# A change to a kernel

A Trainium2 kernel in raw Bass. Each change is traced through the code before it is run; then its result is given, and at the end why.

## The inputs

From the reference program:

~~~python
D_MODEL = 1024
BATCH = 1
SEQ = 1024
DEPTH = 1
N_BRANCH = 4
HEADS = 4
BRANCH_WIDTH = D_MODEL // 4
HEAD_DV = BRANCH_WIDTH // HEADS
RET_DK = HEAD_DV // 2
GLA_DK = HEAD_DV // 2
HGRN_DK = HEAD_DV
RWKV_N = HEAD_DV
RWKV_W_LORA = 64
RWKV_A_LORA = 64
RWKV_G_LORA = 128
GLA_GATE_LORA = 16
GLA_GATE_TEMP = 16.0
CHUNK = 64
RET_ROPE_BASE = 10000.0
RWKV_DECAY_SCALE = 0.6065306597126334
D_FF = 2816
FFN_CONV_WIDTH = 3
PLE_DIM = 256
LN_EPS = 1e-5
HEAD_EPS = 1e-6
RWKV_GN_EPS = 64e-5
ALPHA = (2.0 * DEPTH) ** 0.25
BETA = (8.0 * DEPTH) ** -0.25
RET_COLS = (HEADS * RET_DK, HEADS * RET_DK, BRANCH_WIDTH, BRANCH_WIDTH)
RWKV_COLS = (BRANCH_WIDTH, BRANCH_WIDTH, BRANCH_WIDTH, RWKV_W_LORA, RWKV_A_LORA, RWKV_G_LORA)
GLA_COLS = (HEADS * GLA_DK, HEADS * GLA_DK, BRANCH_WIDTH, GLA_GATE_LORA, BRANCH_WIDTH)
HGRN_COLS = (HEADS * HGRN_DK, HEADS * HGRN_DK, BRANCH_WIDTH, BRANCH_WIDTH)
N_IN = sum(GROUP_COLS)
_first_inputs = first_inputs
HEAD_DIM = 64
BLK = 128
def setup_inputs(seed=0):
    out = dict(first_inputs(seed))
    for name, value in second_inputs(seed + 1).items():
        if name != "x":
            out[name + "_2"] = value
    return out
def setup_inputs(seed=0):
    import zlib
    import numpy as np
    out = dict(_drawn_inputs(seed))
    spreads = {}
    factors = {'norm_mix_g_2': 8.0, 'pool_scale_2': 3.346, 'norm_mlp_g_2': 5.903}
    for name, (base, spread) in spreads.items():
        noise = np.random.default_rng([zlib.crc32(name.encode()), seed]).standard_normal(out[name].shape)
        drawn = base * np.exp(spread * noise) if base else spread * noise
        out[name] = jnp.asarray(drawn.astype(out[name].dtype))
    for name, factor in factors.items():
        out[name] = (out[name] * factor).astype(out[name].dtype)
    return out
~~~

## The kernel

This version passes the check below. Parts that the changes do not touch are left out, as marked.

~~~python
from contextlib import ExitStack
import numpy as np
from concourse import mybir
F32 = mybir.dt.float32
F32R = mybir.dt.float32r
I32 = mybir.dt.int32
ACT = mybir.ActivationFunctionType
ALU = mybir.AluOpType
AX = mybir.AxisListType.X
P = 128
T = 1024
D = 1024
KT = D // P
# ... lines 14 to 17 left out
FF = 2816
FF2 = 4096
NEG = -1e30
# ... lines 21 to 26 left out
KB = 1024
# ... lines 28 to 30 left out
OFF_LOW = 2 * KB
OFF_TAIL = OFF_LOW + 8 * KB
END = 229344
class Space:
    def __init__(self, nc, name, *stretches):
        self.nc, self.name, self.free = nc, name, [list(s) for s in stretches]
# ... lines 37 to 45 left out
class Signals(ExitStack):
    def __init__(self, nc, phase):
        super().__init__()
        self.nc, self.phase, self.made = nc, phase, {}
    def __getitem__(self, name):
        if name not in self.made:
            self.made[name] = self.nc.alloc_semaphore(f"{self.phase}_{name}")
# ... lines 53 to 61 left out
class Core:
    def __init__(self, nc):
        self.nc = nc
        at = nc.alloc_sbuf_tensor_at
        self.xh = at("x_hi", [P, KT, T], F32R, offset=OFF_XH)
        self.xl = at("x_lo", [P, KT, T], F32R, offset=OFF_XL)
        self.a = at("acc", [P, KT, T], F32, offset=OFF_A)
        self.wr = at("w_raw", [P, 2, KT, P], F32, offset=OFF_WR)
        self.wh = at("w_hi", [P, 2, KT, P], F32R, offset=OFF_WH)
        self.wl = at("w_lo", [P, 2, KT, P], F32R, offset=OFF_WL)
        self.gate = at("gate", [P, 2, T], F32, offset=OFF_LOW)
        self.stat, self.square = self.gate[:, 0, :], self.gate[:, 1, :]
        self.ps = nc.alloc_psum_tensor("psum", [P, 8, 512], F32)
# ... lines 75 to 83 left out
class Stores:
    def __init__(self, nc):
        self.sems, self.count = [nc.alloc_semaphore(f"gate_stored{s}") for s in range(2)], [0, 0]
# ... lines 87 to 90 left out
class Filler:
    def __init__(self, core, st, sig, ident, stores):
        self.c, self.st, self.sig, self.ident, self.stores = core, st, sig, ident, stores
        self.items, self.halves, self.ended = [], [], []
        self.at = self.k = self.taken = self.split = 0
        self.place = -1
    def product(self, src, dst, rows=P):
# ... lines 98 to 122 left out
    def chunks(self, pe, count, place=None):
        st, c = self.st, self.c
        self.place = self.place if place is None else place
        for i in range(count):
# ... lines 127 to 131 left out
            bank = c.ps[:, 6 + h, :]
# ... lines 133 to 157 left out
    def take(self, act, place):
        while self.taken < len(self.ended) and self.ended[self.taken] <= place:
            q = self.taken
            self.taken += 1
            n, h = q // 2, q % 2
            stored = self.items[n][3]
            self.st.done(act, self.halves[q])
            if h == 0 and stored:
                act.wait_ge(self.stores.sems[n % 2], 16 * stored)
            act.activation(self.c.gate[:, n % 2, half(h)], self.c.ps[:, 6 + h, :], ACT.Copy
                           ).then_inc(self.sig["g_taken"], 1)
            self.st.hi(act, self.halves[q])
# ... lines 170 to 173 left out
class Ahead:
    def __init__(self, sig, stores, made, pairs, free):
        self.sig, self.stores, self.made, self.pairs, self.free = sig, stores, made, pairs, free
# ... lines 177 to 181 left out
        for dst, src in self.pairs:
# ... lines 183 to 186 left out
class Ring:
    def __init__(self, core, sig, steps, pairs, fill, table):
        self.c, self.sig, self.steps, self.pairs, self.fill, self.table = core, sig, steps, pairs, fill, table
        self.place = {step: i for i, step in enumerate(steps)}
    def bank(self, name, unit):
        i = self.place[name, unit] % self.pairs
        return self.c.ps[:, 2 * i:2 * i + 2, :].rearrange("p a b -> p (a b)")
# ... lines 194 to 209 left out
def linear_mixer(nc, core, name, kind, mem, z, zv, zi, z_in, v_in, made, yh, yl, y0, k, stores, first_slot, lead, table_of,
# ... lines 211 to 233 left out
    scale = 1.0 / 16.0 if gla else 1.0
# ... lines 235 to 254 left out
    with ExitStack() as ctx:
        sig = ctx.enter_context(Signals(nc, name))
        st = Stream(core, sig, fetched=True, first=first_slot)
# ... lines 258 to 269 left out
        def later(x, L):
# ... lines 271 to 405 left out
        def _(act):
            def deviation(n):
                if ret:
                    fill.take(act, ring.place["mean", n])
                    act.wait_ge(sig["out_mean"], n + 1)
                    act.activation(sq, t0, ACT.Square).then_inc(sig["sq"], 1)
                b = ring.full_act(act, "var", n)
                act.wait_ge(sig["eps"], 1)
                if ret:
                    act.activation(t1, b[:, 0:H], ACT.Sqrt, bias=epst[:, 0:1]).then_inc(sig["out_var"], 1)
                    return
                act.activation(t1, b[:, 0:H], ACT.Ln, bias=epst[:, 0:1]).then_inc(sig["out_var"], 1)
                act.wait_ge(sig["out_var"], n + 1)
                act.activation(t1, t1, ACT.Exp, scale=-0.5).then_inc(sig["rstd"], 1)
# ... lines 420 to 502 left out
        def _(dve):
# ... lines 504 to 537 left out
            for n, (u, hf) in enumerate(units):
# ... lines 539 to 567 left out
                else:
# ... lines 569 to 582 left out
                    def take(i):
# ... lines 584 to 589 left out
                        if i < 7:
                            L = LEVELS[i]
# ... lines 592 to 597 left out
                        dve.sem_inc(sig["taken"], 1)
# ... lines 599 to 651 left out
        def _(pool):
# ... lines 653 to 663 left out
            for n, (u, hf) in enumerate(units):
# ... lines 665 to 688 left out
                else:
                    for i in range(7):
# ... lines 691 to 693 left out
                        L = LEVELS[i]
# ... lines 695 to 715 left out
def rwkv_mixer(nc, core, mem, z, yh, yl, y0, k, stores, first_slot, lead, table, fill_plan, ahead, next_in, cut):
# ... lines 717 to 722 left out
    at_, bt, kt, vt = (mem(n, [P, 4, P]) for n in ("a_tok", "b_tok", "k_tok", "v_tok"))
    l16, l32, l64 = (mem(n, [P, H])[:, :] for n in ("l16", "l32", "l64"))
    y, sq, sd, bv = (mem(n, [P, H])[:, :] for n in ("y", "sq", "sd", "bv"))
# ... lines 726 to 729 left out
    ident, heads, hmean, ones = (mem(n, [P, P]) for n in ("ident", "heads", "head_mean", "ones"))
# ... lines 731 to 765 left out
    with ExitStack() as ctx:
        sig = ctx.enter_context(Signals(nc, name))
        st = Stream(core, sig, fetched=True, first=first_slot)
# ... lines 769 to 939 left out
        def _(act):
# ... lines 941 to 957 left out
            for n, (u, hf) in enumerate(units):
# ... lines 959 to 980 left out
                act.activation(e3, e3, ACT.Exp, scale=-RWKV_DECAY).then_inc(sig["e3"], 1)
                c3 = j4v(c)
                act.activation(em[:, :], c3[:, :, P // 2 - 1], ACT.Exp, scale=-RWKV_DECAY).then_inc(sig["em"], 1)
                act.activation(ecm[:, :], ecm[:, :], ACT.Exp, scale=-RWKV_DECAY).then_inc(sig["ecm"], 1)
                act.activation(eend[:, :], c3[:, :, P - 1], ACT.Exp, scale=-RWKV_DECAY).then_inc(sig["eend"], 1)
# ... lines 986 to 999 left out
                act.activation(flat(jt[0:B, :, :]), b[0:B, :], ACT.Copy).then_inc(sig["out_TW64"], 1)
# ... lines 1001 to 1010 left out
        def _(dve):
            dve.memset(epst[:, 0:1], 1e-12).then_inc(sig["eps"], 1)
            dve.memset(epst[:, 1:2], 64e-5).then_inc(sig["eps"], 1)
# ... lines 1014 to 1021 left out
            def output(n):
                par = lambda i: pc[:, units[n][0], i:i + 1]
                need(dve, n, "out_mean", "sqy", "rsd")
                dve.tensor_tensor(y, y, sd, ALU.mult).then_inc(sig["yn"], 1)
# ... lines 1026 to 1176 left out
class Attention:
# ... lines 1178 to 1180 left out
    def __init__(self, core, st, sig, mem, more, qks, vs, scratch, gates, k, w, gate0):
        self.c, self.st, self.sig, self.qks, self.vs, self.scratch, self.gates, self.k = (
            core, st, sig, qks, vs, scratch, gates, k)
        self.w, self.gate0 = w, gate0
        self.ob, self.sb = mem("out", [P, 2, NC, 4, 66]), mem("scores", [P, 2, 4, 2 * P])
        self.bias, self.neg = mem("bias", [P, 2, 2, P]), mem("neg_max", [P, 2, 4])
# ... lines 1187 to 1193 left out
        self.halves = []
# ... lines 1195 to 1208 left out
    def sync(self, sp):
        sig, scratch = self.sig, self.scratch
        sp.dma_start(self.ident[:, :], self.k["ident"]).then_inc(sig["ident"], 16)
        for h in range(14):
            if h >= 2:
                sp.wait_ge(sig["scored"], 2 * min(h - 1, 12))
            if h < 12:
                sp.dma_start(self.bias[:, h % 2], self.k["att_bias"][:, h]).then_inc(sig[f"bias{h % 2}"], 16)
# ... lines 1217 to 1234 left out
    def half(self, pe, q, first=0, end=KT):
        st, c, i, h = self.st, self.c, q // 2, q % 2
# ... lines 1237 to 1264 left out
        sig = self.sig
# ... lines 1266 to 1313 left out
    def vector(self, dve):
        sig = self.sig
        for n, (g, h, hf) in enumerate(self.UNITS):
# ... lines 1317 to 1319 left out
            dve.wait_ge(sig[f"bias{head % 2}"], 16 * (head // 2 + 1))
# ... lines 1321 to 1359 left out
    def take(self, act, q):
        i, h = q // 2, q % 2
        self.st.done(act, self.halves[q])
        if q >= 4:
            act.wait_ge(self.sig[f"g_stored{q % 4}"], 16 * (q // 4))
        act.activation(self.c.gate[:, i % 2, half(h)], self.c.ps[:, 7, :], ACT.Copy).then_inc(self.sig["g_taken"], 1)
        if h == 0:
            self.st.fetch(act, i + 2)
        else:
            self.st.hi(act, self.halves[q])
        if q:
            self.store(act, q - 1)
    def scalar(self, act):
        sig = self.sig
# ... lines 1374 to 1381 left out
        for n, (g, h, hf) in enumerate(self.UNITS):
            act.wait_ge(sig["neg"], n + 1)
            c0 = P if g == 2 else 0
            for i in range(4):
                ins = act.activation(self.sb[:, n % 2, i, c0:2 * P], self.sb[:, n % 2, i, c0:2 * P], ACT.Exp,
                                     bias=self.neg[:, n % 2, i:i + 1], accum_out=self.ob[:, g % 2, 4 * hf + i, h, 65:66])
                ins.then_inc(sig["exp" if i == 3 else "exp_part"], 1)
# ... lines 1389 to 1400 left out
class Chain:
    def __init__(self, dve, sem, count=0):
        self.dve, self.sem, self.count = dve, sem, count
    def __call__(self, ins):
        self.count += 1
        ins.then_inc(self.sem, 1)
        self.dve.wait_ge(self.sem, self.count)
class Stream:
    def __init__(self, core, sig, fetched=False, first=0):
        self.c, self.sig, self.fetched, self.first = core, sig, fetched, first
        self.strips, self.ends, self.places, self.turns = [], [], [], [0] * 4
        self.sp_at = self.act_at = self.pool_at = self.pe_at = 0
    def strip(self, src, nk=KT, rows=P, width=P):
# ... lines 1414 to 1436 left out
    def bank(self, t, h=0):
        return self.c.ps[:, 2 * self.places[t][0] + h, :]
    def slot(self, t):
        return self.c.slot(self.places[t][0])
    def done(self, eng, t):
        eng.wait_ge(self.sig["mm"], t + 1)
    def taken(self, eng, t):
        s, n = self.places[t]
        eng.wait_ge(self.sig[f"out{s}"], n + 1)
    def out(self, ins, t):
        ins.then_inc(self.sig[f"out{self.places[t][0]}"], 1)
# ... lines 1448 to 1458 left out
    def hi(self, act, t=-1, n=None):
        while self.act_at < (n or len(self.strips)):
            i = self.act_at
            if i >= 2:
                if self.ends[i - 2] > t:
                    return
                act.wait_ge(self.sig["mm"], self.ends[i - 2] + 1)
            self.act_at += 1
            if i == 0 and self.fetched:
                act.sem_inc(self.sig["w_hi"], 1)
                continue
            act.wait_ge(self.sig[f"w_raw{self.place(i)}"], 16 * (i // 2 + 1))
            act.activation(self.view(self.c.wh, i), self.view(self.c.wr, i), ACT.Copy).then_inc(self.sig["w_hi"], 1)
# ... lines 1472 to 1491 left out
    def product(self, pe, t, i, x_hi, x_lo, col=0, halves=(0, 1), before=None):
# ... lines 1493 to 1510 left out
class Merge:
    def __init__(self, core, st, sig, raw, prod, branches, gates):
        self.c, self.st, self.sig, self.raw, self.prod, self.gates = core, st, sig, raw, prod, gates
        self.tiles, self.branches = [], branches
        self.n_added = lambda m: KT * (len(branches) - 2) + m + 1
# ... lines 1516 to 1524 left out
    def tensor(self, pe, n, before=None):
# ... lines 1526 to 1531 left out
        sig, st = self.sig, self.st
# ... lines 1533 to 1539 left out
        sig, st = self.sig, self.st
# ... lines 1541 to 1555 left out
class MixOut:
    EARLY = 6
    def __init__(self, core, st, sig, merge, mh, ml, w, residual=None):
        self.c, self.st, self.sig, self.merge, self.mh, self.ml, self.residual = core, st, sig, merge, mh, ml, residual
        self.tiles, self.w = {}, w
    def plan(self, h, m):
        i = self.st.strip(col_strip(self.w, m * P, 0))
        self.tiles[h, m] = (self.st.tile(i), i)
# ... lines 1564 to 1574 left out
    def split_hi(self, act, k):
# ... lines 1576 to 1578 left out
        act.activation(self.mh[:, k, :], self.c.a[:, k, :], ACT.Copy).then_inc(self.sig["m_hi"], 1)
# ... lines 1580 to 1603 left out
def half(h):
    return slice(512 * h, 512 * h + 512)
class Sums:
    def __init__(self, core, st, sig, name):
        self.c, self.st, self.sig, self.name, self.count = core, st, sig, name, 0
# ... lines 1609 to 1618 left out
class HalfNorm:
    def __init__(self, core, st, sig, name, sums, ones, eps, w, b, sq, rstd, rms=None):
        self.c, self.st, self.sig, self.name, self.sums = core, st, sig, name, sums
        self.ones, self.eps, self.w, self.b, self.sq, self.rstd, self.rms = ones, eps, w, b, sq, rstd, rms
        self.tm, self.tv, self.tr = {}, {}, {}
    def s(self, what):
        return self.sig[f"{self.name}_{what}"]
# ... lines 1626 to 1640 left out
        self.tensor_squares(pe, h, self.tr[h], "rms")
    def centre(self, dve, h):
        t = self.tm[h]
        self.st.done(dve, t)
        for k in range(KT):
            ins = dve.tensor_tensor(self.c.a[:, k, half(h)], self.c.a[:, k, half(h)], self.st.bank(t), ALU.subtract)
            if k < KT - 1:
                ins.then_inc(self.s("centred"), 1)
# ... lines 1649 to 1657 left out
    def add(self, dve, h, name, squared):
        x = self.sq[:, 0, half(h)]
        for k in range(1, KT):
            dve.wait_ge(self.s(squared), KT * h + k + 1)
# ... lines 1662 to 1664 left out
    def deviation(self, act, t, eps):
        self.st.done(act, t)
        self.st.out(act.activation(self.rstd[:, :], self.st.bank(t), ACT.Sqrt, bias=eps), t)
    def sd(self, act, h):
        if h:
            act.wait_ge(self.s("y" if self.rms else "scaled"), KT * h)
        self.deviation(act, self.tv[h], self.eps[:, 0:1])
    def scale(self, dve, h):
        self.st.taken(dve, self.tv[h])
        dve.reciprocal(self.rstd[:, :], self.rstd[:, :]).then_inc(self.s("rstd"), 1)
        dve.wait_ge(self.s("rstd"), h + 1)
        for k in range(KT):
            dst = self.c.a[:, k, half(h)]
            dve.tensor_tensor(dst, dst, self.rstd[:, :], ALU.mult).then_inc(self.s("scaled"), 1)
    def affine(self, act, h, ks):
        for k in ks:
# ... lines 1681 to 1685 left out
            if self.rms is None:
                act.activation(self.c.xh[:, k, half(h)], dst, ACT.Copy).then_inc(self.s("x_hi"), 1)
# ... lines 1688 to 1691 left out
    def rms_rstd(self, dve, h):
        self.st.taken(dve, self.tr[h])
        dve.reciprocal(self.rstd[:, :], self.rstd[:, :]).then_inc(self.s("rms_rstd"), 1)
        dve.wait_ge(self.s("rms_rstd"), h + 1)
        dve.wait_ge(self.s("affine"), KT * (h + 1))
    def rms_scale(self, dve, h, ks):
        g, _, y = self.rms
        for k in ks:
# ... lines 1700 to 1702 left out
            dve.scalar_tensor_tensor(out=y[:, k % 2, :], in0=self.c.a[:, k, half(h)], scalar=g[:, k:k + 1],
                                     in1=self.rstd[:, :], op0=ALU.mult, op1=ALU.mult).then_inc(self.s("y"), 1)
# ... lines 1705 to 1708 left out
    def rms_hi(self, act, h, ks):
        for k in ks:
            act.wait_ge(self.s("y"), KT * h + k + 1)
            act.activation(self.c.xh[:, k, half(h)], self.rms[2][:, k % 2, :], ACT.Copy).then_inc(self.s("x_hi"), 1)
    def x_lo(self, dve, h, ks):
        for k in ks:
            src = self.c.a[:, k, half(h)] if self.rms is None else self.rms[2][:, k % 2, :]
            dve.wait_ge(self.s("x_hi"), KT * h + k + 1)
# ... lines 1717 to 1720 left out
class Ple:
    def __init__(self, core, st, sig, raw, ph, pl, proj, gate, p_in, w_gate, w_proj):
        self.c, self.st, self.sig, self.p_in = core, st, sig, p_in
        self.raw, self.ph, self.pl, self.proj, self.gate = raw, ph, pl, proj, gate
        self.w_gate, self.w_proj = w_gate, w_proj
        self.proj_tiles, self.gate_tiles = [], []
# ... lines 1727 to 1735 left out
    def split_hi(self, act):
        act.wait_ge(self.sig["p"], 16)
        act.activation(self.ph[:, :, :], self.raw[:, :, :], ACT.Copy).then_inc(self.sig["p_hi"], 1)
# ... lines 1739 to 1770 left out
class Ffn:
    CHUNKS = ((0, 8), (8, 8), (16, 6))
    def __init__(self, core, st, sig, hh, hl, u, h, taps, carry, w_up, w_down):
        self.c, self.st, self.sig, self.hh, self.hl, self.u, self.h = core, st, sig, hh, hl, u, h
        self.taps, self.carry, self.w_up, self.w_down = taps, carry, w_up, w_down
        self.ups, self.downs = [], []
    def plan_up(self, c, j):
        st, (f0, n) = self.st, self.CHUNKS[min(c, 2)]
# ... lines 1779 to 1790 left out
    def cols(self, halves):
        return half(halves[0]) if len(halves) == 1 else slice(0, T)
    def psum(self, t, halves):
        return self.st.bank(t, halves[0]) if len(halves) == 1 else self.st.slot(t)
    def tensor_up(self, pe, g):
        f, j, halves, tu, iu, tv, iv = self.ups[g]
# ... lines 1797 to 1799 left out
        m, halves, t, i = self.downs[KT * c + m]
# ... lines 1801 to 1803 left out
    def scalar_up(self, act, g):
        f, j, halves, tu, iu, tv, iv = self.ups[g]
        cols, st = self.cols(halves), self.st
        st.hi(act, tu)
        st.done(act, tu)
        if halves == (0,):
            act.activation(self.carry[:, j, :], self.psum(tu, halves)[:, 510:512], ACT.Copy).then_inc(self.sig["carry"], 1)
# ... lines 1811 to 1816 left out
        act.activation(self.hh[:, j, cols], self.h[:, cols], ACT.Copy).then_inc(self.sig["h_hi"], 1)
    def vector_up(self, dve, g):
        f, j, halves, tu, iu, tv, iv = self.ups[g]
        cols, st, ps = self.cols(halves), self.st, self.psum(tu, halves)
# ... lines 1821 to 1841 left out
        f, j, halves, tu, iu, tv, iv = self.ups[g]
        cols = self.cols(halves)
# ... lines 1844 to 1849 left out
        m, halves, t, i = self.downs[KT * c + m]
# ... lines 1851 to 1853 left out
class Qkv:
    def __init__(self, core, st, sig, qks, vs, vt, ident, w):
        self.c, self.st, self.sig, self.qks, self.vs, self.vt, self.ident, self.w = core, st, sig, qks, vs, vt, ident, w
        self.qk_tiles, self.v_tiles, self.turned = {}, [], []
# ... lines 1858 to 1880 left out
    def ordered(self, g, dst, src, h=None):
# ... lines 1882 to 1890 left out
        dst, src = self.ordered(g, self.qks[g][:, n % 4, :], self.st.bank(t, h), h)
# ... lines 1892 to 1898 left out
        dst, src = self.ordered(n // 2, self.vt[:, n % 2, :], self.st.slot(t))
# ... lines 1900 to 1905 left out
class FirstNorm:
    def __init__(self, core, st, sig, raw, sq, total, ones, eps, w, b, rstd, warm):
        self.c, self.st, self.sig, self.raw, self.sq, self.total = core, st, sig, raw, sq, total
        self.ones, self.eps, self.w, self.b, self.rstd, self.warm = ones, eps, w, b, rstd, warm
        self.tm, self.tv = {}, {}
# ... lines 1911 to 1929 left out
    def centre(self, dve, h):
        t = self.tm[h]
        self.st.done(dve, t)
        for k in range(KT):
            ins = dve.tensor_tensor(self.raw[:, k, half(h)], self.raw[:, k, half(h)], self.st.bank(t), ALU.subtract)
            if k < KT - 1:
                ins.then_inc(self.sig["centred"], 1)
# ... lines 1937 to 1962 left out
    def deviation(self, act, h):
        t, r = self.tv[h], self.rstd[:, half(h)]
        self.st.done(act, t)
        self.st.out(act.activation(r, self.st.bank(t), ACT.Ln, bias=self.eps[:, 0:1]), t)
        self.st.taken(act, t)
        act.activation(r, r, ACT.Exp, scale=-0.5).then_inc(self.sig["rstd"], 1)
    def scale(self, dve, h, k):
        x = self.raw[:, k, half(h)]
        dve.scalar_tensor_tensor(out=x, in0=x, scalar=self.w[:, k:k + 1], in1=self.rstd[:, half(h)], op0=ALU.mult,
                                 op1=ALU.mult).then_inc(self.sig["scaled"], 1)
    def hi(self, act, h, k):
        x, bias = self.raw[:, k, half(h)], self.b[:, k:k + 1]
        act.wait_ge(self.sig["scaled"], KT * h + k + 1)
        if k % 2:
            act.activation(x, x, ACT.Identity, bias=bias).then_inc(self.sig["biased"], 1)
            act.wait_ge(self.sig["biased"], KT // 2 * h + k // 2 + 1)
            act.activation(self.c.xh[:, k, half(h)], x, ACT.Copy).then_inc(self.sig["x_hi"], 1)
        else:
            act.activation(self.c.xh[:, k, half(h)], x, ACT.Identity, bias=bias).then_inc(self.sig["x_hi"], 1)
    def lo_even(self, dve, h, k):
        dve.wait_ge(self.sig["x_hi"], KT * h + k + 1)
# ... lines 1984 to 1986 left out
    def lo_odd(self, pool, h, k):
        pool.wait_ge(self.sig["x_hi"], KT * h + k + 1)
# ... lines 1989 to 1992 left out
def first_group(nc, core, a, k, z, ahead):
    at_ = nc.alloc_sbuf_tensor_at
    raw, sq = (at_(n, [P, KT, T], F32, offset=OFF_S + 32 * KB * i) for i, n in enumerate(("x_in", "x_sq")))
    mem = Space(nc, "first", (OFF_T, END))
    total, rstd, ones = mem("sum", [P, T]), mem("rstd", [P, T]), mem("ones", [P, P])
    w, b, mu, om, carry = (mem(n, [P, KT]) for n in ("w", "b", "mu", "one_mu", "carry"))
    eps, warm = mem("eps", [P, 1]), mem("warm", [P, 1])
    with ExitStack() as ctx:
        sig = ctx.enter_context(Signals(nc, "first"))
        st = Stream(core, sig)
        norm = FirstNorm(core, st, sig, raw, sq, total, ones[:, :], eps, w, b, rstd, warm)
        strips = [(h, j) for h in range(2) for j in range(KT)]
        tiles = {}
# ... lines 2006 to 2028 left out
        def mix(act, h, j):
            t = tiles[h, j][0]
            st.done(act, t)
            act.activation(z[:, j, half(h)], st.bank(t, h), ACT.Copy, scale=om[:, j:j + 1]).then_inc(sig["mixed"], 1)
# ... lines 2033 to 2035 left out
        def _(sp):
            sp.dma_start(ones[:, :], k["mean"]).then_inc(sig["ones"], 16)
# ... lines 2038 to 2044 left out
        def _(pe):
            pe.wait_ge(sig["ones"], 16)
# ... lines 2047 to 2056 left out
        def _(act):
            act.wait_ge(sig["eps"], 1)
            act.activation(warm[:, :], eps[:, :], ACT.Ln).then_inc(sig["warm"], 1)
# ... lines 2060 to 2084 left out
        def _(dve):
            dve.memset(eps[:, :], 1e-5).then_inc(sig["eps"], 1)
# ... lines 2087 to 2095 left out
            def scales(h, between):
                dve.wait_ge(sig["rstd"], h + 1)
# ... lines 2098 to 2123 left out
def middle_group(nc, core, a, k, branches, gates, stores, qks, vs, residual, ahead, first):
    at_ = nc.alloc_sbuf_tensor_at
# ... lines 2126 to 2138 left out
    ones, taps, carry = mem("ones", [P, P]), mem("taps", [P, 3, FF // P]), mem("carry", [P, 6, 2])
    w1, b1, w2, b2, g2 = (mem(n, [P, KT]) for n in ("mix_w", "mix_b", "ffn_w", "ffn_b", "rms_g"))
    eps, eps_rms, rstd = mem("eps", [P, 1]), mem("eps_rms", [P, 1]), mem("rstd", [P, T // 2])
    NCONST = 16 * 8
    with ExitStack() as ctx:
        sig = ctx.enter_context(Signals(nc, "mid"))
        sig.made.update((f"gate_stored{s}", sem) for s, sem in enumerate(stores.sems))
        st = Stream(core, sig, fetched=True, first=first)
# ... lines 2147 to 2158 left out
        early, later = range(KT // 2), range(KT // 2, KT)
# ... lines 2160 to 2272 left out
        def _(act):
# ... lines 2274 to 2285 left out
            act.wait_ge(sig["eps"], 2)
# ... lines 2287 to 2363 left out
        def _(dve):
            dve.memset(eps[:, :], 1e-5).then_inc(sig["eps"], 1)
            dve.memset(eps_rms[:, :], 1e-6).then_inc(sig["eps"], 1)
# ... lines 2367 to 2455 left out
class AttentionMerge:
    def __init__(self, core, st, sig, mem, turn_mem, att, ah, al, k):
        self.c, self.st, self.sig, self.att, self.ah, self.al = core, st, sig, att, ah, al
        self.groups = mem("groups", [P, NC, 3, 4 * 66])
        self.w, self.r = mem("weights", [P, 3, NC, 4]), mem("sums", [P, 3, NC, 4])
        self.acc, self.tmp = turn_mem("merged", [P, NC, 256]), turn_mem("term", [P, NC, 256])
        self.tiles = []
# ... lines 2463 to 2468 left out
    def vector(self, dve):
        sig, w, r, acc, tmp = self.sig, self.w, self.r, self.acc, self.tmp
# ... lines 2471 to 2478 left out
        for g in range(3):
            ins = dve.tensor_tensor(w[:, g], m[g], top, ALU.subtract)
            if g < 2:
                link(ins)
        ins.then_inc(sig["diff"], 1)
# ... lines 2484 to 2498 left out
    def weigh(self, act):
        act.wait_ge(self.sig["diff"], 1)
        act.activation(self.w[:, :, :, :], self.w[:, :, :, :], ACT.Exp).then_inc(self.sig["e"], 1)
# ... lines 2502 to 2509 left out
    def hi(self, act, h):
        t = self.tiles[h]
        self.st.done(act, t)
        act.activation(self.ah[:, h, :], self.st.slot(t), ACT.Copy).then_inc(self.sig["a_hi"], 1)
# ... lines 2514 to 2517 left out
class Pool:
    ORDER = [2 * g + s for g in reversed(range(4)) for s in range(2)]
    def __init__(self, core, st, sig, att, pz, ph, pl, fix, wg, sc, w):
        self.c, self.st, self.sig, self.att, self.pz, self.ph, self.pl = core, st, sig, att, pz, ph, pl
        self.fix, self.wg, self.sc, self.w = fix, wg, sc, w
        self.ins, self.outs = [], []
    def plan_in(self, n):
        i = self.st.strip(col_strip(self.w, 3 * ATT_W, self.ORDER[n], width=PG), KT, P, PG)
        self.ins.append((self.st.tile(i), i))
# ... lines 2527 to 2533 left out
    def take(self, act, n):
        t = self.ins[n][0]
        self.st.hi(act, t)
        self.st.done(act, t)
        self.st.out(act.activation(self.pz[:, self.ORDER[n], :], self.st.slot(t)[0:PG, :], ACT.Copy), t)
# ... lines 2539 to 2544 left out
        src, d, b = pz[:, tile, :], 1, 0
# ... lines 2546 to 2554 left out
    def tensor_mix(self, pe, o):
# ... lines 2556 to 2558 left out
        for h in range(2):
            for kk in range(2):
                last = pe.matmul(self.st.bank(t, h)[0:PG, :], self.wg[:, 2 * g + kk, (o % 2) * PG:(o % 2) * PG + PG],
                                 self.pz[:, 2 * g + kk, half(h)], start=(kk == 0), stop=(kk == 1))
        last.then_inc(self.sig["mm"], 1)
    def hi(self, act, o):
        t = self.outs[o]
        self.st.hi(act, t)
        self.st.done(act, t)
        act.activation(self.ph[0:PG, o, :], self.st.slot(t)[0:PG, :], ACT.Copy, scale=self.sc[:, o:o + 1]
                       ).then_inc(self.sig["p_hi"], 1)
    def lo(self, dve, o):
        t = self.outs[o]
        dve.wait_ge(self.sig["p_hi"], o + 1)
        self.st.out(dve.scalar_tensor_tensor(out=self.pl[0:PG, o, :], in0=self.st.slot(t)[0:PG, :],
# ... lines 2574 to 2583 stand in the diff
        self.tiles[h] = self.st.tile()
    def start(self, pool):
        pool.memset(self.c.stat, 0.0).then_inc(self.s("sum"), 1)
    def square(self, act, t, m, h):
        n = self.squares
        self.squares += 1
        self.st.taken(act, t)
# ... lines 2591 to 2593 left out
    def add(self, pool, h):
        n = self.adds
        self.adds += 1
        pool.wait_ge(self.s("sq"), n + 1)
        pool.wait_ge(self.s("sum"), n + 1)
        dst = self.c.stat[:, half(h)]
        pool.tensor_tensor(dst, dst, self.c.square[:, half(n % 2)], ALU.add).then_inc(self.s("sum"), 1)
# ... lines 2601 to 2634 stand in the diff
    def store(self, sp, h, out):
        for k in range(KT):
            sp.wait_ge(self.s("y"), KT * h + k + 1)
            sp.dma_start(out[k * P:k * P + P, half(h)], self.c.a[:, k, half(h)]).then_inc(self.s("stored"), 16)
class Mlp:
    CHUNKS = FF2 // (KT * P)
    def __init__(self, core, st, sig, hh, hl, relu, h, w_in, w_out):
        self.c, self.st, self.sig, self.hh, self.hl, self.relu, self.h = core, st, sig, hh, hl, relu, h
        self.w_in, self.w_out = w_in, w_out
        self.ins, self.outs = [], []
    def plan_in(self, c, j, halves=(0, 1)):
        i = self.st.strip(col_strip(self.w_in, (KT * c + j) * P, 0))
        self.ins.append((j, halves, self.st.tile(i), i))
    def plan_out(self, c, m, halves=(0, 1)):
        i = self.st.strip(col_strip(self.w_out, m * P, 0, rows=D, row0=c * D))
        self.outs.append((m, halves, self.st.tile(i), i, len(self.ins) - KT))
    def cols(self, halves):
        return half(halves[0]) if len(halves) == 1 else slice(0, T)
    def psum(self, t, halves):
        return self.st.bank(t, halves[0]) if len(halves) == 1 else self.st.slot(t)
    def tensor_in(self, pe, g, before=None):
        j, halves, t, i = self.ins[g]
        self.st.product(pe, t, i, *x_parts(self.c), halves=halves, before=before)
    def tensor_out(self, pe, n):
# ... lines 2659 to 2684 stand in the diff
        cols = self.cols(halves)
        self.st.lo(pool, t)
        pool.wait_ge(self.sig["h_hi"], g + 1)
        pool.tensor_tensor(self.hl[:, j, cols], self.h[:, g % 2, cols], self.hh[:, j, cols].bitcast(F32), ALU.subtract
                           ).then_inc(self.sig["h_lo"], 1)
    def add(self, dve, n):
        m, halves, t, i, g0 = self.outs[n]
        self.st.done(dve, t)
        dst = self.c.a[:, m, self.cols(halves)]
        self.st.out(dve.tensor_tensor(dst, dst, self.psum(t, halves), ALU.add), t)
def second_group(nc, core, a, k, out, gates, qks, vs, residual, gate0, first):
    at_ = nc.alloc_sbuf_tensor_at
    att_mem, att_more = Space(nc, "att", (OFF_A, OFF_A + 32 * KB)), Space(nc, "att", (OFF_T + 8 * KB, OFF_T + 16 * KB))
    a_mem, turn_mem = Space(nc, "beside", (OFF_A, OFF_A + 32 * KB)), Space(nc, "beside", (OFF_S + 48 * KB, OFF_T))
    ah, al = (at_(n, [P, 2, T], F32R, offset=OFF_S + 8 * KB * i) for i, n in enumerate(("a_hi", "a_lo")))
    pz = at_("pool_z", [PG, 8, T], F32, offset=OFF_S + 16 * KB)
    ph, pl = (at_(n, [PG, 8, T], F32R, offset=OFF_XH + 32 * KB * i) for i, n in enumerate(("pool_hi", "pool_lo")))
    raw = at_("merge2_raw", [P, 4, T], F32, offset=OFF_T)
# ... lines 2703 to 2709 stand in the diff
    scratch = nc.dram_tensor("attention", (T, 3, 4 * 66), F32, kind="Internal").ap()
    NCONST = 16 * 6
    with ExitStack() as ctx:
        sig = ctx.enter_context(Signals(nc, "second"))
        st = Stream(core, sig, fetched=True, first=first)
        att = Attention(core, st, sig, att_mem, att_more, qks, vs, scratch, gates, k, a["w_in_2"], gate0)
        am = AttentionMerge(core, st, sig, a_mem, turn_mem, att, ah, al, k)
        pool_ = Pool(core, st, sig, att, pz, ph, pl, fix, wg, sc, a["w_in_2"])
        merge = Merge(core, st, sig, raw, core.gate,
# ... lines 2719 to 2725 stand in the diff
        att.plan()
        for n in range(8):
            pool_.plan_in(n)
            if n == 5:
# ... lines 2730 to 2735 left out
        for h in range(2):
            for m in range(KT):
                mix.plan(h, m)
                if (h, m) == (1, 1):
                    rms.plan(0)
        for h in range(2):
            for j in range(KT):
                mlp.plan_in(0, j, (h,))
                if (h, j) == (0, 1):
                    rms.plan(1)
        for c in range(LAST):
            if c:
                for j in range(KT):
                    mlp.plan_in(c, j)
            for m in range(KT):
                mlp.plan_out(c, m)
        for h in range(2):
            for j in range(KT):
                mlp.plan_in(LAST, j, (h,))
                if (h, j) == (1, 1):
                    last.plan(0)
# ... lines 2757 to 2762 stand in the diff
        @block.sync
        def _(sp):
            att.sync(sp)
            for dst, src in ((sc, a["pool_scale_2"]), (ones, k["mean"]), (g_mlp, a["norm_mlp_g_2"]),
# ... lines 2767 to 2816 left out
        def _(act):
# ... lines 2818 to 2822 left out
            for n in range(8):
                pool_.take(act, n)
# ... lines 2825 to 2841 left out
                mix.split_hi(act, m)
            act.wait_ge(sig["eps"], 1)
            for h in range(2):
                for m in range(KT):
# ... lines 2846 to 2889 stand in the diff
            att.vector(dve)
            am.vector(dve)
            dve.wait_ge(sig["consts"], NCONST)
            att.all_stored(dve)
# ... lines 2894 to 2902 left out
            for q in range(KT, 2 * KT + 1):
                merge.vector(dve, q)
            for m in range(mix.EARLY, KT):
                mix.split_lo(dve, m)
# ... lines 2907 to 2923 stand in the diff
                        mlp.square(dve, IN0 + KT * (c - 1) + j)
                for m in range(KT):
                    mlp.add(dve, KT * c + m)
# ... lines 2927 to 2939 stand in the diff
            att.gpsimd(pool)
            for n in range(8):
                st.lo(pool, pool_.ins[n][0])
            for t, n, m, *_ in merge.tiles:
# ... lines 2944 to 2947 left out
            rms.start(pool)
            for h in range(2):
                for m in range(KT):
                    st.lo(pool, mix.t(h, m))
                    rms.add(pool, h)
            for g in range(2 * KT):
                mlp.lo(pool, g)
                if g == 2:
                    st.done(pool, rms.tiles[1])
# ... lines 2957 to 2969 left out
def constants():
# ... lines 2971 to 2979 left out
    bias = np.full((P, 12, 2, P), NEG)
# ... lines 2981 to 3021 left out
def program(nc, a, out):
    core = Core(nc)
# ... lines 3024 to 3028 left out
    gates = nc.dram_tensor("gates", (4 * D, T), F32, kind="Internal").ap()
# ... lines 3030 to 3105 left out
    residual = nc.dram_tensor("residual", (D, T), F32, kind="Internal").ap()
# ... lines 3107 to 3147 left out
~~~

## The check

Each version is built for the chip and then run in the instruction-level simulator with its race detector on. The run must end, and the outputs must be finite and agree with the reference within bounds. A version can fail by a data race, a semaphore race, a deadlock, NaN or inf, wrong values, a read of memory that it has not written, or a refusal by the build. The simulator fills memory that was never written with NaN and refuses most reads of bytes that still belong to an earlier tile.

## Change 1, to the kernel above

~~~diff
--- before.py
+++ after.py
@@ -2574,10 +2574,16 @@
                                              scalar=self.sc[:, o:o + 1], in1=self.ph[0:PG, o, :].bitcast(F32),
                                              op0=ALU.mult, op1=ALU.subtract), t)
 class Rms:
-    def __init__(self, core, st, sig, name, ones, eps, g, rstd, y=None):
+    def __init__(self, core, st, sig, name, ones, eps, g, rstd=None):
         self.c, self.st, self.sig, self.name = core, st, sig, name
-        self.ones, self.eps, self.g, self.rstd, self.y = ones, eps, g, rstd, y
-        self.tiles, self.squares, self.adds = {}, 0, 0
+        self.ones, self.eps, self.g, self.rstd = ones, eps, g, rstd
+        self.tiles, self.squares, self.adds, self.later = {}, 0, 0, {}
+    def use(self, h, root, y0, y1):
+        self.later[h] = [self.st.bank(t, h) for t in (root, y0, y1)]
+    def root(self, h):
+        return self.later[h][0] if self.later else self.rstd[:, :]
+    def y(self, h, k):
+        return self.later[h][1 + k % 2]
     def s(self, what):
         return self.sig[f"{self.name}_{what}"]
     def plan(self, h):
@@ -2601,34 +2607,33 @@
     def tensor(self, pe, h):
         pe.wait_ge(self.s("sum"), 1 + KT * (h + 1))
         self.st.sum(pe, self.tiles[h], self.ones, [self.c.stat[:, half(h)]])
-    def sd(self, act, h):
-        t = self.tiles[h]
-        if h:
+    def deviation(self, act, h):
+        t, r = self.tiles[h], self.root(h)
+        if h and not self.later:
             act.wait_ge(self.s("y"), KT)
         self.st.done(act, t)
-        self.st.out(act.activation(self.rstd[:, :], self.st.bank(t), ACT.Sqrt, bias=self.eps), t)
-    def reciprocal(self, dve, h):
-        self.st.taken(dve, self.tiles[h])
-        dve.reciprocal(self.rstd[:, :], self.rstd[:, :]).then_inc(self.s("rstd"), 1)
+        self.st.out(act.activation(r, self.st.bank(t), ACT.Ln, bias=self.eps), t)
+        self.st.taken(act, t)
+        act.activation(r, r, ACT.Exp, scale=-0.5).then_inc(self.s("rstd"), 1)
+    def scale(self, dve, h, ks):
         dve.wait_ge(self.s("rstd"), h + 1)
-    def scale(self, dve, h, ks):
         for k in ks:
             src, n = self.c.a[:, k, half(h)], KT * h + k
-            if self.y is not None and n >= 2:
+            if self.later and n >= 2:
                 dve.wait_ge(self.s("x_lo"), n - 1)
-            dve.scalar_tensor_tensor(out=src if self.y is None else self.y[:, k % 2, :], in0=src, scalar=self.g[:, k:k + 1],
-                                     in1=self.rstd[:, :], op0=ALU.mult, op1=ALU.mult).then_inc(self.s("y"), 1)
-            if self.y is not None and k:
+            dve.scalar_tensor_tensor(out=self.y(h, k) if self.later else src, in0=src, scalar=self.g[:, k:k + 1],
+                                     in1=self.root(h), op0=ALU.mult, op1=ALU.mult).then_inc(self.s("y"), 1)
+            if self.later and k:
                 self.lo(dve, h, k - 1)
-        if self.y is not None and k == KT - 1:
+        if self.later and k == KT - 1:
             self.lo(dve, h, k)
     def hi(self, act, h, ks):
         for k in ks:
             act.wait_ge(self.s("y"), KT * h + k + 1)
-            act.activation(self.c.xh[:, k, half(h)], self.y[:, k % 2, :], ACT.Copy).then_inc(self.s("x_hi"), 1)
+            act.activation(self.c.xh[:, k, half(h)], self.y(h, k), ACT.Copy).then_inc(self.s("x_hi"), 1)
     def lo(self, dve, h, k):
         dve.wait_ge(self.s("x_hi"), KT * h + k + 1)
-        dve.tensor_tensor(self.c.xl[:, k, half(h)], self.y[:, k % 2, :], self.c.xh[:, k, half(h)].bitcast(F32),
+        dve.tensor_tensor(self.c.xl[:, k, half(h)], self.y(h, k), self.c.xh[:, k, half(h)].bitcast(F32),
                           ALU.subtract).then_inc(self.s("x_lo"), 1)
     def done(self, eng, h, k):
         eng.wait_ge(self.s("x_lo"), KT * h + k + 1)
@@ -2659,26 +2664,22 @@
         m, halves, t, i, g0 = self.outs[n]
         self.st.product(pe, t, i, lambda k: self.hh[:, k, :], lambda k: self.hl[:, k, :], halves=halves,
                         before=lambda k: pe.wait_ge(self.sig["h_lo"], g0 + k + 1))
-    def take(self, act, g):
-        j, halves, t, i = self.ins[g]
-        cols = self.cols(halves)
-        self.st.hi(act, t)
-        self.st.done(act, t)
-        if g >= 2:
-            act.wait_ge(self.sig["squared"], g - 1)
-        self.st.out(act.activation(self.relu[:, g % 2, cols], self.psum(t, halves), ACT.Relu), t)
     def square(self, dve, g):
         j, halves, t, i = self.ins[g]
         cols = self.cols(halves)
-        self.st.taken(dve, t)
+        dve.wait_ge(self.sig["relu"], g + 1)
         if g >= 2:
             dve.wait_ge(self.sig["h_lo"], g - 1)
-        r = self.relu[:, g % 2, cols]
-        dve.tensor_tensor(self.h[:, g % 2, cols], r, r, ALU.mult).then_inc(self.sig["squared"], 1)
+        self.st.out(dve.tensor_tensor(self.h[:, g % 2, cols], self.psum(t, halves), self.relu[:, g % 2, cols], ALU.mult), t)
     def hi(self, act, g):
         j, halves, t, i = self.ins[g]
         cols = self.cols(halves)
-        act.wait_ge(self.sig["squared"], g + 1)
+        self.st.done(act, t)
+        if g >= 2:
+            self.st.taken(act, self.ins[g - 2][2])
+        act.activation(self.relu[:, g % 2, cols], self.psum(t, halves), ACT.Relu).then_inc(self.sig["relu"], 1)
+        self.st.hi(act, t)
+        self.st.taken(act, t)
         act.activation(self.hh[:, j, cols], self.h[:, g % 2, cols], ACT.Copy).then_inc(self.sig["h_hi"], 1)
     def lo(self, pool, g):
         j, halves, t, i = self.ins[g]
@@ -2703,7 +2704,7 @@
     mh, ml = (at_(n, [P, KT, T], F32R, offset=OFF_S + 32 * KB * i) for i, n in enumerate(("m2_hi", "m2_lo")))
     hh, hl = (at_(n, [P, KT, T], F32R, offset=OFF_S + 32 * KB * i) for i, n in enumerate(("mlp_h_hi", "mlp_h_lo")))
     relu, h_ = (at_(n, [P, 2, T], F32, offset=OFF_T + 8 * KB * i) for i, n in enumerate(("mlp_relu", "mlp_h")))
-    rstd, y = at_("mlp_rstd", [P, T // 2], F32, offset=OFF_TAIL), at_("mlp_y", [P, 2, T // 2], F32, offset=OFF_TAIL + 2 * KB)
+    rstd = at_("out_rstd", [P, T // 2], F32, offset=OFF_TAIL)
     mem = Space(nc, "second", (OFF_T + 16 * KB, END))
     wg, sc, fix = mem("w_grp", [PG, 8, 2 * PG]), mem("scale", [PG, 8]), mem("fix", [PG, 4, 16])
     ones, g_mlp, g_out, eps = mem("ones", [P, P]), mem("mlp_g", [P, KT]), mem("out_g", [P, KT]), mem("eps", [P, 1])
@@ -2719,7 +2720,7 @@
                       [(a["w_att_out_2"], lambda kt: ah[:, kt, :], lambda kt: al[:, kt, :], P),
                        (a["w_pool_out_2"], lambda kt: ph[0:PG, kt, :], lambda kt: pl[0:PG, kt, :], PG)], gates)
         mix = MixOut(core, st, sig, merge, mh, ml, a["w_out_2"], residual)
-        rms = Rms(core, st, sig, "mlp", ones[:, :], eps[:, 0:1], g_mlp, rstd, y)
+        rms = Rms(core, st, sig, "mlp", ones[:, :], eps[:, 0:1], g_mlp)
         mlp = Mlp(core, st, sig, hh, hl, relu, h_, a["w_mlp_in_2"], a["w_mlp_out_2"])
         last = Rms(core, st, sig, "out", ones[:, :], eps[:, 0:1], g_out, rstd)
         LAST = mlp.CHUNKS - 1
@@ -2757,6 +2758,8 @@
             for m in range(KT):
                 mlp.plan_out(LAST, m, (h,))
         last.plan(1)
+        for h in range(2):
+            rms.use(h, *(mlp.ins[KT * h + j][2] for j in range(1, 4)))
         IN0, INL = 2 * KT, (LAST + 1) * KT
         st.sp_at = att.COUNT + 2
         block = ctx.enter_context(nc.Block())
@@ -2846,44 +2849,32 @@
                     st.hi(act, mix.t(h, m))
                     rms.square(act, mix.t(h, m), m, h)
                     if (h, m) == (1, 2):
-                        rms.sd(act, 0)
+                        rms.deviation(act, 0)
                     if h and m >= 4:
                         rms.hi(act, 0, range(2 * m - 8, 2 * m - 6))
             for h in range(2):
                 for j in range(KT):
-                    g = KT * h + j
-                    mlp.take(act, g)
-                    if g:
-                        mlp.hi(act, g - 1)
-                    if (h, j) == (0, 2):
-                        rms.sd(act, 1)
-                    if h == 0 and j >= 4:
-                        rms.hi(act, 1, range(2 * j - 8, 2 * j - 6))
-            mlp.hi(act, 2 * KT - 1)
+                    mlp.hi(act, KT * h + j)
+                    if (h, j) == (0, 1):
+                        rms.deviation(act, 1)
+                    if h == 0 and 2 <= j <= 5:
+                        rms.hi(act, 1, range(2 * j - 4, 2 * j - 2))
             for c in range(LAST):
                 if c:
                     for j in range(KT):
-                        g = IN0 + KT * (c - 1) + j
-                        mlp.take(act, g)
-                        if j:
-                            mlp.hi(act, g - 1)
-                    mlp.hi(act, g)
+                        mlp.hi(act, IN0 + KT * (c - 1) + j)
                 for m in range(KT):
                     st.hi(act, mlp.outs[KT * c + m][2])
             for h in range(2):
                 for j in range(KT):
-                    g = INL + KT * h + j
-                    mlp.take(act, g)
-                    if j:
-                        mlp.hi(act, g - 1)
-                    if (h, j) == (1, 2):
-                        last.sd(act, 0)
-                mlp.hi(act, g)
+                    mlp.hi(act, INL + KT * h + j)
+                    if (h, j) == (1, 1):
+                        last.deviation(act, 0)
                 for m in range(KT):
                     t = mlp.outs[KT * (LAST + h) + m][2]
                     st.hi(act, t)
                     last.square(act, t, m, h)
-            last.sd(act, 1)
+            last.deviation(act, 1)
         @block.vector
         def _(dve):
             dve.memset(eps[:, :], 1e-6).then_inc(sig["eps"], 1)
@@ -2907,17 +2898,13 @@
             for h in range(2):
                 for m in range(KT):
                     mix.vector(dve, h, m)
-                    if (h, m) == (1, 2):
-                        rms.reciprocal(dve, 0)
                     if h and m >= 4:
                         rms.scale(dve, 0, range(2 * m - 8, 2 * m - 6))
             for h in range(2):
                 for j in range(KT):
                     mlp.square(dve, KT * h + j)
-                    if (h, j) == (0, 2):
-                        rms.reciprocal(dve, 1)
-                    if h == 0 and j >= 4:
-                        rms.scale(dve, 1, range(2 * j - 8, 2 * j - 6))
+                    if h == 0 and 2 <= j <= 5:
+                        rms.scale(dve, 1, range(2 * j - 4, 2 * j - 2))
             for c in range(LAST):
                 if c:
                     for j in range(KT):
@@ -2927,13 +2914,10 @@
             for h in range(2):
                 for j in range(KT):
                     mlp.square(dve, INL + KT * h + j)
-                    if (h, j) == (1, 2):
-                        last.reciprocal(dve, 0)
                     if h and j >= 4:
                         last.scale(dve, 0, range(2 * j - 8, 2 * j - 6))
                 for m in range(KT):
                     mlp.add(dve, KT * (LAST + h) + m)
-            last.reciprocal(dve, 1)
             last.scale(dve, 1, range(KT))
         @block.gpsimd
         def _(pool):
~~~

### Trace

1. Hunks in order.
 - `Rms.__init__`: `y` goes. `use` stores three PSUM banks per half in `later`. `root` and `y` pick a bank, or `rstd` in SBUF.
 - `sd` and `reciprocal` become `deviation` on ScalarE (Ln, then Exp with scale -0.5). `scale`, `hi`, `lo` read `root(h)` and `y(h, k)`. Semaphores: `rstd`, `y`, `x_hi`, `x_lo`, `out{s}`.
 - `Mlp`: `take` goes. `hi` does Relu, then the copy. `square` multiplies PSUM by `relu` and frees the tile. `relu` is a new semaphore, `squared` goes.
 - `second_group`: `mlp_y` goes, `rstd` is renamed. `rms.use(h, ...)` gets tiles `mlp.ins[KT*h + 1..3]`.
 - ScalarE, VectorE: calls reordered, `reciprocal` calls removed.

2. Operand rules. `scale` has in0 `c.a` (SBUF) and in1 `root` (PSUM). `lo` has in0 `y` (PSUM) and in1 `xh` (SBUF). `square` has PSUM times SBUF `relu`. Each VectorE instruction has one PSUM tensor input, the most the Trainium skill's PSUM page allows. The PSUM writes are fp32, and each bank holds 512 fp32, the half width. GpSimd's `lo` still reads `h` and `hh` in SBUF. Legal.

3. `Mlp.hi` / `square`. Question: is `relu[g % 2]` overwritten too early? For g = 2, ScalarE waits `taken(ins[0])`, raised by `square(0)`, the reader of `relu[0]`. `square(2)` waits `relu` >= 3 and `h_lo` >= 1, so `h[0]` has been read by `lo(0)`, which itself waited `h_hi` >= 1, so the copy is also finished. `hi(g)` then waits `taken(ins[g])` before reading `h`. VectorE reads the PSUM tile only after the Relu has incremented `relu`, so the two engines do not meet in that bank. Closed.

4. `deviation`. Ln writes `r` and increments `out{s}`; `self.st.taken(act, t)` waits for it before Exp reads `r`. Exp increments `rstd`, and `scale` waits `h + 1`. For `last` with h = 1, `if h and not self.later` waits `y` >= 8, which is the end of `scale(0)` over the shared SBUF `rstd`. For `rms` the two halves have separate roots, so omitting that wait loses nothing there. Values: exp(-0.5 ln(v + eps)) is 1/sqrt. Closed.

5. Order of waits, half 1. ScalarE: `hi(0)`, `hi(1)`, `deviation(1)`, `hi(2)`, `rms.hi(1, 0..1)`. VectorE: `square(0)`, `square(1)`, `square(2)`, `scale(1, 0..1)`. In `scale`, k = 0 (n = 8) waits `x_lo` >= 7, given by half 0. k = 1 (n = 9) waits 8, writes y, then `lo(0)` waits `x_hi` >= 9, which ScalarE gives after y = 9. j = 3, 4, 5 take k = 2 to 7, and `lo(7)` closes the half. No cycle among the printed lines; the PE list stands in lines left out.

6. Which banks does `use` name? `bank(t, h)` is `ps[:, 2 * places[t][0] + h]`, so half 0 uses the even bank of each slot. The mlp input products of half 0 also use the even bank: `psum` returns `bank(t, halves[0])`. The mix tiles of half 1 presumably sit in the odd banks, which would keep them clear of half 0's buffers.

7. Slots by hand. `turns` has 4 entries, two banks each. The body of `tile` is left out; its calls here all take no slot argument (`self.st.tile(i)`, `self.st.tile()`), so a turn through four slots is the reading the printed lines support. Let rms tile 0 have index x. After it: mix (1,2) to (1,7) are x+1 to x+6, `ins[0]` is x+7, `ins[1]` x+8, then `rms.plan(1)` at `(h, j) == (0, 1)` takes x+9, `ins[2]` x+10, `ins[3]` x+11. Relative slots: `ins[0]` 3, `ins[1]` 0, rms tile 1 in 1, `ins[2]` 2, `ins[3]` 3.

8. So for half 0, root is slot 0, y0 slot 2, y1 slot 3. Root shares the bank of rms tile 0, and Ln works in place there: harmless, since nothing else needs the sum. But y1 is in the even bank of slot 3, the bank into which `ins[0]` accumulates. The three tiles were picked to leave out `ins[0]`, yet the extra rms tile puts `ins[3]` exactly four tiles after `ins[0]`.

9. Question: is y1 finished before the product of `ins[0]` starts? The product needs all of x half 0 in the end, but `done(eng, h, k)` waits `x_lo` >= KT*h + k + 1, one k at a time, and `tensor_in` hands a `before` to the product, whose sibling in `tensor_out` is a lambda of k. The PE call is left out; this helper gives it that shape. The first matmul then needs only `x_lo` >= 1.

10. Timing of y1's uses. VectorE runs `scale(0, 0..1)` after mix.vector(1,4), and so on; `scale(0, 6..7)` follows mix.vector(1,7), which needs the PE to have finished mix (1,7). By then `lo(0)` to `lo(4)` are past, since `lo(k - 1)` runs after the write of k, and `lo(5)` falls in k = 6. The PE, once it has issued mix (1,7), goes to `ins[0]` with its k = 0 wait already met. VectorE still has to write y for k = 7 into slot 3's even bank, ScalarE to read it in `rms.hi`, VectorE to read it in `lo(7)`.

11. Does another wait hold the PE? A slot wait on the previous occupant of slot 3, mix (1,4), is met when VectorE took that tile. The y writes increment `y` and not `out{s}`, so the slot bookkeeping does not know about them. Nothing printed orders the first matmul of `ins[0]` after `lo(7)`. The matmul and the y1 accesses are unordered on one bank. The Trainium skill's PSUM page says that two engines on one bank and quadrant collide and that the hardware does not arbitrate.

12. `ins[1]` and `ins[2]`: their products come after that of `ins[0]`, which needs `x_lo` >= 8 for its last k, so root and y0 are finished. Fine.

13. Half 1: `ins[4..11]` are x+12 to x+19. `ins[8]` is slot 0, `ins[9]` slot 1, `ins[10]` slot 2, `ins[11]` slot 3, with no extra tile between them. The odd banks of slots 1, 2, 3 are clear of `ins[8]`, and the half-0 products in flight use even banks. Mix half 1's odd banks were taken before the squares that feed the sum. This half closes.

14. Weighing. The operand rules, the relu pipeline, the Ln/Exp chain and half 1 hold. Half 0's y1 shares a bank with `ins[0]`, whose product can start while k = 7 (or an earlier odd k) is still in that bank. The doubt is the slot rule and the PE's `before`, both left out. Wrong values could follow, but the race detector meets the unordered PSUM accesses first. The forecast is a data race in PSUM between the PE's first mlp product and the y buffer.

Verdict before the run: it fails with a data race (chance of passing: 22 in 100).

### Result

The version failed with a data race.

~~~text
PsumBankConflict: PSUM bank conflict (core 0): PE WRITE(psum) and the earlier DVE WRITE(psum) both use PSUM bank 6, partitions 0-31, and nothing orders them: the earlier instruction is DVE instruction #1379 and engine PE is only synchronized with DVE instructions through #1374.
Prior Instruction I-28459 : DVE TensorScalarPtr wait:S[second_mlp_x_lo]>=4 out=[dt.float32@psum_set+3072:[[4096, 128], [1, 512]]] in=[dt.float32@acc_51_set+5120:[[8192, 128], [1, 512]], dt.float32@second_mlp_g_19808_set+5:[[8, 128], [1, 1]], dt.float32@psum_set:[[4096, 128], [1, 512]]] op0=AluOpType.mult reverse0=False op1=AluOpType.mult reverse1=False apply_transpose=False is_tensor_scalar_addr=False is_scalar_tensor_tensor=True is_tensor_tensor_scan=False negate_second_output=False  update:S[second_mlp_y]++1
Current Instruction I-22897 :  PE Matmult wait:S[second_mlp_x_lo]>=1 out=[dt.float32@psum_set+3072:[[4096, 128], [1, 512]]] in=[dt.float32r@x_hi_49_set:[[8192, 128], [1, 512]], dt.float32r@w_hi_53_set+1024:[[2048, 128], [1, 128]]] start_tensor_calc=True stop_tensor_calc=False tile_size=(128, 128) tile_position=(0, 0) 
~~~

## Trying a fix

Steps 8 to 11 found this fault. PE's `x_lo`>=1 matmul writes `psum_set+3072`, bank 6, for `ins[0]`; DVE #1379 writes y1 there for k = 5 (`acc_51_set+5120`), while PE is synchronized only through #1374. A repair must give half 0's y1 another bank: `rms.tiles[1]`, slot 1, bank 2.

~~~diff
--- before.py
+++ after.py
@@ -2759,6 +2759,6 @@
                 mlp.plan_out(LAST, m, (h,))
         last.plan(1)
-        for h in range(2):
-            rms.use(h, *(mlp.ins[KT * h + j][2] for j in range(1, 4)))
+        rms.use(0, mlp.ins[1][2], mlp.ins[2][2], rms.tiles[1])
+        rms.use(1, *(mlp.ins[KT + j][2] for j in range(1, 4)))
         IN0, INL = 2 * KT, (LAST + 1) * KT
         st.sp_at = att.COUNT + 2
~~~

Half 0 now uses banks 0, 4 and 2, while `ins[0]` fills bank 6. The next matmuls into those three banks, of `ins[1]`, rms tile 1 and `ins[2]`, follow the product of `ins[0]`, which needs `x_lo` >= 8. Mix half 1 likely stays in odd banks, and mix (0,7), the earlier user of bank 2, was already taken by VectorE. Half 1 is unchanged. The remaining risk is a second fault in the reordered waits, hidden until now; it weighs little. Chance of passing: 86 in 100.

The patched version passed the check.

The patched version passed, which confirms that moving half 0's y1 to bank 2 clears the conflict; it was not run on a chip. The patch cures the fault: it adds no wait and gives up neither an overlap nor a part of the change. Another bank is not the only repair, as the "must" before the patch has it: holding the first matmul of `ins[0]` until `x_lo` >= 8 would also order the accesses, but would give up the overlap of that product with the last `y` work. The forecast's mix half 1 in odd banks and its order of the PE's products rest on left-out lines, and the pass agrees with both.

## Why change 1 failed

The deciding rule is that two engines sharing a bank and quadrant need an order between them. It is in the message and in the Trainium skill's PSUM page: the hardware does not arbitrate, and a collision raises an error and damages data, so a run on a chip could return wrong values. The kernel before change 1 kept y in the SBUF tensor `mlp_y`, outside every bank.

The trace in hindsight. Steps 7 to 9 decided it: the slot count put y1 and `ins[0]` into one bank, and the per-k wait let the PE start. The message names k = 5, which step 14 covers as "an earlier odd k"; step 10 worked through k = 7.

Steps 7, 9 and 10 rested on left-out lines: the four-slot turn, the PE's `before`, and the PE's order after mix (1,7). The message bears out the first two for the tiles in question. Step 6's "presumably" on the mix tiles of half 1 stays unprinted. The patched version keeps `ins[9]` to `ins[11]` for half 1, as step 13 closed it.

To carry over. When a change borrows the PSUM bank of a tile planned for later as scratch, count the slot turns, extra tiles included, to find every other tile in that bank. For each, check that the scratch use starts only after the tile's last access, or that the tile's first matmul is ordered after the last scratch access and not only after that of the first k.
